# A change to a kernel

A Trainium2 kernel in raw Bass. Each change is traced through the code before it is run; then its result is given, and at the end why.

## The inputs

From the reference program:

~~~python
D_MODEL = 2048
BATCH = 1
SEQ = 512
DEPTH = 2
CHUNK = 64
Q_BLOCK = 2 * CHUNK
N_A = (DEPTH + 1) // 2
N_B = DEPTH - N_A
D_RNN = 5 * D_MODEL // 4
LRU_BLOCKS = 10
LRU_BW = D_RNN // LRU_BLOCKS
CONV_W = 4
LRU_C = 8.0
N_HEADS = 16
HEAD_DIM = 128
D_ATTN = N_HEADS * HEAD_DIM
EPS = 1e-6
kernel_name = "hawk_stickbreak_yoco_trunk"
_drawn_inputs = setup_inputs
def setup_inputs(seed: int = 0) -> dict:
    key = jax.random.key(seed)
    ks = jax.random.split(key, 20)
    def nrm(k, shape, scale):
        return jax.random.normal(k, shape, jnp.float32) * scale
    x = nrm(ks[0], (BATCH, SEQ, D_MODEL), 1.0)
    a_norm = 1.0 + nrm(ks[1], (N_A, D_MODEL), 0.01)
    a_w_in = nrm(ks[2], (N_A, D_MODEL, 2 * D_RNN), D_MODEL ** -0.5)
    a_conv_w = nrm(ks[3], (N_A, CONV_W, D_RNN), CONV_W ** -0.5)
    a_conv_b = nrm(ks[4], (N_A, D_RNN), 0.01)
    a_w_r = nrm(ks[5], (N_A, LRU_BLOCKS, LRU_BW, LRU_BW), LRU_BW ** -0.5)
    a_b_r = nrm(ks[6], (N_A, D_RNN), 0.01)
    a_w_i = nrm(ks[7], (N_A, LRU_BLOCKS, LRU_BW, LRU_BW), LRU_BW ** -0.5)
    a_b_i = nrm(ks[8], (N_A, D_RNN), 0.01)
    u = jax.random.uniform(ks[9], (N_A, D_RNN), jnp.float32, minval=0.9, maxval=0.999)
    a_root = u ** (1.0 / LRU_C)
    a_lambda = jnp.log(a_root) - jnp.log1p(-a_root)
    a_w_out = nrm(ks[10], (N_A, D_RNN, D_MODEL), D_RNN ** -0.5)
    kv_norm = 1.0 + nrm(ks[11], (D_MODEL,), 0.01)
    w_kv = nrm(ks[12], (D_MODEL, 2 * D_ATTN), D_MODEL ** -0.5)
    b_norm = 1.0 + nrm(ks[13], (N_B, D_MODEL), 0.01)
    b_w_in = nrm(ks[14], (N_B, D_MODEL, 2 * D_ATTN), D_MODEL ** -0.5)
    b_w_out = nrm(ks[15], (N_B, D_ATTN, D_MODEL), D_ATTN ** -0.5)
    final_norm = 1.0 + nrm(ks[16], (D_MODEL,), 0.01)
    return {
        "x": x, "a_norm": a_norm, "a_w_in": a_w_in, "a_conv_w": a_conv_w,
        "a_conv_b": a_conv_b, "a_w_r": a_w_r, "a_b_r": a_b_r, "a_w_i": a_w_i,
        "a_b_i": a_b_i, "a_lambda": a_lambda, "a_w_out": a_w_out,
        "kv_norm": kv_norm, "w_kv": w_kv, "b_norm": b_norm, "b_w_in": b_w_in,
        "b_w_out": b_w_out, "final_norm": final_norm,
    }
def setup_inputs(seed=0):
    import zlib
    import numpy as np
    out = dict(_drawn_inputs(seed))
    spreads = {}
    factors = {'a_norm': 8.0,
     'a_b_r': 8.0,
     'a_b_i': 8.0,
     'kv_norm': 8.0,
     'b_norm': 8.0,
     'final_norm': 5.808}
    for name, (base, spread) in spreads.items():
        noise = np.random.default_rng([zlib.crc32(name.encode()), seed]).standard_normal(out[name].shape)
        drawn = base * np.exp(spread * noise) if base else spread * noise
        out[name] = __import__('jax').numpy.asarray(drawn.astype(out[name].dtype))
    for name, factor in factors.items():
        out[name] = (out[name] * factor).astype(out[name].dtype)
    return out
~~~

## The kernel

This version passes the check below. Parts that the changes do not touch are left out, as marked.

~~~python
from contextlib import ExitStack
import concourse.bass as bass
from concourse import mybir
F32 = mybir.dt.float32
F32R = mybir.dt.float32r
ACT = mybir.ActivationFunctionType
ALU = mybir.AluOpType
AX = mybir.AxisListType
P = 128
S = 512
D = 2048
R = 2560
KD = D // P
KR = R // P
TT = S // P
HEADS = 16
PAIRS = HEADS // 2
BLOCKS = 10
EPS = 1e-6
LRU_C = 8.0
SCALE = float(P) ** -0.5
RING = 4
# ... lines 23 to 34 stand in the diff
GAIN_ROWS, A_ROWS, B_ROWS = (C_GA, KD), (0, C_BI), (C_BI, C_GA - C_BI)
X_CHUNKS = (0, 2, 4, 8, 12, 16)
FULL_GROUPS, U_HALF, U_LAST = 3, 48, 56
Z_AT = {3: (4, 0), 2: (5, 0), 0: (5, 384), 1: (6, 0)}
WT_AT = {0: (4, 0), 1: (5, 0), 3: (5, 384), 2: (6, 0)}
W_OFF = {0: 0, 1: 128, 2: 384, 3: 768}
K_OFF = {0: 0, 1: 129, 2: 386, 3: 771}
WT_OFF = {0: 0, 1: 512, 3: 896, 2: 1024}
# ... lines 43 to 48 stand in the diff
    with ExitStack() as ctx:
        def sb(name, shape, dt=F32, scope=ctx):
            return scope.enter_context(nc.sbuf_tensor(name, shape, dt))
        def gap(name, size, scope=ctx):
            sb(name, [P, size // 4], F32, scope)
        def sem(name):
            return ctx.enter_context(nc.semaphore(name))
        ident = sb("ident", [P, P])
        ones = sb("ones", [P, P])
        cT = sb("cT", [P, NC])
# ... lines 59 to 63 left out
        rs_tok = sb("rs_tok", [P, TT])
# ... lines 65 to 67 left out
        rb = sb("rb", [P, S])
        stage = sb("stage", [P, RING, 512])
        w_hi = sb("w_hi", [P, RING, 512], F32R)
        w_lo = sb("w_lo", [P, RING, 512], F32R)
        x_hi = sb("x_hi", [P, KD, S], F32R)
        x_lo = sb("x_lo", [P, KD, S], F32R)
        with ExitStack() as mem12:
            y_hi = sb("y_hi", [P, KR, S], F32R, mem12)
            y_lo = sb("y_lo", [P, KR, S], F32R, mem12)
# ... lines 77 to 81 left out
            with ExitStack() as mem1:
# ... lines 83 to 85 left out
                gate = sb("gate", [P, 2, S], F32, mem1)
                rbuf = sb("rbuf", [P, 2, S], F32, mem1)
                tbuf = sb("tbuf", [P, 2, S], F32, mem1)
                abuf = sb("abuf", [P, 2, S], F32, mem1)
                xbp = sb("xbp", [P, 2, S + 4], F32, mem1)
            with ExitStack() as mem2:
# ... lines 92 to 97 stand in the diff
            x1_f = sb("x1_f", [P, 4, S], F32, mem34)
            with ExitStack() as mem3:
                q_hi = sb("q_hi", [P, 2, S], F32R, mem3)
                q_lo = sb("q_lo", [P, 2, S], F32R, mem3)
                k_hi = sb("k_hi", [P, 2, S], F32R, mem3)
                k_lo = sb("k_lo", [P, 2, S], F32R, mem3)
                v_hi = sb("v_hi", [P, TT, 2 * P], F32R, mem3)
                v_lo = sb("v_lo", [P, TT, 2 * P], F32R, mem3)
                sg = sb("sg", [P, 2, S], F32, mem3)
                kf = sb("kf", [P, 2, S], F32, mem3)
# ... lines 108 to 118 left out
        ps = [ctx.enter_context(nc.psum_tensor(f"ps{b}", [P, S], F32)) for b in range(8)]
# ... lines 120 to 124 left out
        hi_ready = sem("hi_ready")
        lo_ready = sem("lo_ready")
        w_used = sem("w_used")
# ... lines 128 to 141 left out
        rb_ready = sem("rb_ready")
# ... lines 143 to 164 left out
        x1_lo_ready = sem("x1_lo_ready")
        acc_step = sem("acc_step")
        stat_ready = sem("stat_ready")
        g_taken = sem("g_taken")
        g_sig = sem("g_sig")
        sg_ready = sem("sg_ready")
# ... lines 171 to 176 stand in the diff
        sig_ready = sem("sig_ready")
        stick_ready = sem("stick_ready")
        wgt_masked = sem("wgt_masked")
        wgt_ready = sem("wgt_ready")
        wt_turned = sem("wt_turned")
        wt_hi_ready = sem("wt_hi_ready")
        wt_lo_ready = sem("wt_lo_ready")
        pv_done = sem("pv_done")
        o_f = sem("o_f")
        o_hi_ready = sem("o_hi_ready")
        o_lo_ready = sem("o_lo_ready")
# ... lines 188 to 192 left out
        rs_ready = sem("rs_ready")
        scaled_a = sem("scaled_a")
        scaled_b = sem("scaled_b")
        stored = sem("stored")
        def f(ap):
            return ap.bitcast(F32)
# ... lines 199 to 212 stand in the diff
            def load(src, j, first, u):
                if not first:
                    sp.wait_ge(lo_ready, u - RING + 1)
                dst = stage[:, j % RING, :]
                if src.shape[0] == 2 * P:
                    dst = dst.rearrange("p (k c) -> p k c", k=2)
                    src = src.rearrange("(k p) c -> p k c", p=P)
                sp.dma_start(dst, src).then_inc(stage_full[j % RING], 16)
            def at(col, width=256):
                return bass.ds(col if isinstance(col, int) else sp.snap(col), width)
            def src1(n, j):
                j = j % 18
                if j >= 16:
                    w = a_w_r if j == 16 else a_w_i
# ... lines 227 to 233 stand in the diff
                sp.dma_start(dst[first:first + src.shape[0], :], src).then_inc(signal, 16)
            def load_x(c):
                a, b = P * X_CHUNKS[c], P * X_CHUNKS[c + 1]
                sp.dma_start(xraw[:, :, a:b], x_v[:, :, a:b]).then_inc(x_in[c], 16)
# ... lines 238 to 253 left out
            for j in range(RING, N1):
                load(src1(j // 18, j), j, False, U1 + j)
            with sp.Fori(1, B1) as it:
                for j in range(N1):
                    load(src1(it * 2 + j // 18, j), j, False, it * N1 + (U1 + j))
            with sp.Fori(0, B2) as it:
                for j in range(N2):
# ... lines 261 to 269 stand in the diff
                    src = b_w_out[0, P * k:P * k + P, 512 * c:512 * c + 512]
                else:
                    k, c = 2 * (j % 8), 6 + (j - U_HALF) // 8
                    src = b_w_out[0, P * k:P * k + 2 * P, 256 * c:256 * c + 256]
                load(src, j, False, U4 + j)
                if j == 14:
                    sp.wait_ge(o_lo_ready, 1 + HEADS)
                    g_row = final_norm.rearrange("(a n) -> a n", a=1)
                    sp.dma_start(g_fin[:, :], g_row.to_broadcast([P, D])).then_inc(g_fin_in, 16)
            o_v = out.rearrange("b (t p) n -> (b t) p n", p=P)
            for t in range(TT):
                for half, scaled in ((1, scaled_b), (0, scaled_a)):
                    sp.wait_ge(scaled, t + 1)
                    c = D // 2 * half
                    sp.dma_start(o_v[t, :, c:c + D // 2], x2[:, t, c:c + D // 2]).then_inc(stored, 16)
            sp.wait_ge(stored, 16 * 2 * TT)
        @block.tensor
        def _(pe):
            def product(dst, a_hi, a_lo, b_hi, b_lo, start, stop, check=True):
                for n, (a, b) in enumerate(((a_hi, b_hi), (a_hi, b_lo), (a_lo, b_hi))):
                    mm = pe.matmul(dst, a, b, start=start and n == 0, stop=stop and n == 2,
                                   skip_group_check=not check)
                return mm
            def unit_t(j, u, bank, m_hi, m_lo, k0, k_end):
                pe.wait_ge(lo_ready, u + 1)
                s = j % RING
                for kk in range(2):
                    for m in range(2):
                        c = 256 * kk + P * m
                        mm = product(ps[bank + m][:, :], w_hi[:, s, c:c + P], w_lo[:, s, c:c + P],
                                     m_hi[:, k0 + kk, :], m_lo[:, k0 + kk, :],
                                     k0 + kk == 0, k0 + kk == k_end - 1)
                mm.then_inc(w_used, 1)
# ... lines 303 to 315 left out
            def spread(nth):
                pe.wait_ge(diag_ready, nth)
                pe.matmul(ps[4][:, :], ones[:, :], diag[:, :, :].rearrange("p t n -> p (t n)"),
                          start=True, stop=True).then_inc(rs_spread, 1)
            def unit1(it, j):
                u = it * N1 + (U1 + j)
                b, jj = j // 18, j % 18
# ... lines 323 to 345 left out
            with pe.Fori(0, B1 - 1) as it:
                for j in range(TURN, N1 + TURN):
                    unit1(it, j)
            for j in range(TURN, N1):
                unit1(B1 - 1, j)
            with pe.Fori(0, B2) as it:
                for j in range(N2):
# ... lines 353 to 377 stand in the diff
                    mm = product(ps[bank][:, c:c + n], q_hi[:, h, P * i:P * i + P], q_lo[:, h, P * i:P * i + P],
# ... lines 379 to 386 stand in the diff
                        mm = pe.transpose(ps[bank][:, c + P * (i - k):c + P * (i - k) + P],
# ... lines 388 to 434 stand in the diff
                                   is_transpose=True, start=m == 0, stop=False, skip_group_check=True)
                return mm
            def unit4(j):
                if j < U_HALF:
                    k, c, heads, n = j % KD, j // KD, 1, 4
                else:
                    k, c, heads, n = 2 * (j % 8), FULL_GROUPS, 2, 2
                if c == 0:
                    pe.wait_ge(o_lo_ready, 1 + k + 1)
                if k == 0:
                    pe.wait_ge(x1_f_ready, 4 * c + n)
                pe.wait_ge(lo_ready, U4 + j + 1)
                s, w = j % RING, 512 // heads
                for kk in range(heads):
# ... lines 449 to 455 stand in the diff
                        mm = product(ps[4 * (c % 2) + t][:, 0:w], o_hi[:, k + kk, P * t:P * t + P],
                                     o_lo[:, k + kk, P * t:P * t + P], w_hi[:, s, w * kk:w * kk + w],
                                     w_lo[:, s, w * kk:w * kk + w], False, k + kk == KD - 1, check=False)
                mm.then_inc(w_used, 1)
            def last_columns():
                pe.wait_ge(x1_f_ready, KD)
                for t in range(TT):
                    add_x1(ps[t], t, KD - 2, 2)
                    for j in range(8):
                        if t == 0:
                            pe.wait_ge(lo_ready, U4 + U_LAST + j + 1)
                        hi_w, lo_w = (last_hi, last_lo) if j < 4 else (w_hi, w_lo)
                        for kk in range(2):
                            k, c = 2 * j + kk, 256 * kk
                            mm = product(ps[t][:, 0:256], o_hi[:, k, P * t:P * t + P], o_lo[:, k, P * t:P * t + P],
# ... lines 471 to 477 stand in the diff
        @block.scalar
        def _(act):
            def split_hi(phase, j, slot):
# ... lines 481 to 486 stand in the diff
                nc.scalar.activation(w_hi[:, slot, 256:512], stage[:, slot, 256:512], ACT.Identity,
                                     scale=cT[:, col + 1:col + 2]).then_inc(hi_ready, 1)
            def hi(phase, j, u):
                act.wait_ge(stage_full[u % RING], 16 * (u // RING + 1))
                if u >= RING:
                    act.wait_ge(w_used, u - RING + 1)
                split_hi(phase, j, u % RING)
            def hi_at(phase, n, base, it, last, q):
                ph, j, off = ahead(phase, n, last, q)
                slot = off % RING
                first = base + off - slot
                act.wait_ge(stage_full[slot], it * (4 * n) + (4 * first + 16))
                act.wait_ge(w_used, it * n + (base + off - RING + 1))
                split_hi(ph, j, slot)
            def x_parts(a, b):
                for k in range(a, b):
                    act.wait_ge(x_turned, k + 1)
                    nc.scalar.copy(x_hi[:, k, :], ps[4 + k % 4][:, :]).then_inc(x_hi_ready, 1)
# ... lines 505 to 524 left out
            def work1(it, pos):
# ... lines 526 to 535 left out
                if pos in range(18, 26) or pos in range(36, 44):
# ... lines 537 to 548 left out
                    if rel == 1:
# ... lines 550 to 553 left out
                        for m in range(2):
                            nc.scalar.activation(abuf[:, m, :], rbuf[:, m, :], ACT.Exp,
                                                 scale=c_neg[:, bass.ds(t0 + m, 1)]).then_inc(a_ready, 1)
# ... lines 557 to 575 left out
            def work2(it, pos):
                for b in range(2):
                    if pos == 10 * b + 11:
                        for m in range(2):
                            act.wait_ge(res_step, it * 8 + (4 * b + m + 3))
                            act.wait_ge(acc_step, it * 4 + (2 * b + m + 1))
# ... lines 582 to 584 left out
            def body2(it, last):
                for q in range(N2):
                    hi_at(2, N2, U2, it, last, q)
                    work2(it, q + LOOK)
                    if last and q + LOOK == 26:
                        act.wait_ge(sqrt_in, 2)
                        nc.scalar.activation(small[:, 1, :], small[:, 1, :], ACT.Sqrt).then_inc(sqrt_out, 1)
# ... lines 592 to 644 stand in the diff
            def square(bank, w, t, c, nth):
                act.wait_ge(x2_taken, nth)
                nc.scalar.activation(bank[:, 0:w], bank[:, 0:w], ACT.Square,
                                     accum_out=ss5[:, t, c:c + 1]).then_inc(x2_sq, 1)
            def squares(c):
                for t in range(TT):
                    square(ps[4 * (c % 2) + t], 512 if c < FULL_GROUPS else 256, t, c, TT * c + t + 1)
            for u in range(AHEAD, N4):
                act.wait_ge(stage_full[u % RING], 16 * ((U4 + u) // RING + 1))
                if u < U_LAST:
                    act.wait_ge(w_used, U4 + u - RING + 1)
                    split_hi(4, u, u % RING)
                elif u < U_LAST + 4:
                    nc.scalar.activation(last_hi[:, u % RING, :], stage[:, u % RING, :],
                                         ACT.Copy).then_inc(hi_ready, 1)
                else:
                    act.wait_ge(w_used, U4 + u - 8 + 1)
# ... lines 662 to 665 left out
            act.wait_ge(lo_ready, UEND)
            for t in range(TT):
# ... lines 668 to 672 left out
                act.wait_ge(rs_ready, 3 + t)
                nc.scalar.activation(x2[:, t, 0:D // 2], x2[:, t, 0:D // 2], ACT.Identity,
                                     scale=rs_tok[:, t:t + 1]).then_inc(scaled_a, 1)
        @block.vector
        def _(dve):
# ... lines 678 to 681 left out
                dve.wait_ge(dve_small, own[0])
            def lo(phase, j, slot, u):
                dve.wait_ge(hi_ready, u + 1)
                col = gain_column(phase, j)
# ... lines 686 to 691 stand in the diff
                nc.vector.scalar_tensor_tensor(w_lo[:, slot, 256:512], stage[:, slot, 256:512],
                                               cT[:, col + 1:col + 2], f(w_hi[:, slot, 256:512]),
                                               ALU.mult, ALU.subtract).then_inc(lo_ready, 1)
            def lo_at(phase, n, base, it, last, q):
                ph, j, off = ahead(phase, n, last, q)
                lo(ph, j, off % RING, it * n + (base + off))
            def rsqrt(total, mean, root, tmp, dst, nth, meanwhile=None):
# ... lines 699 to 706 left out
                nc.vector.tensor_tensor(dst, root, tmp, ALU.mult).then_inc(rs_ready, 1)
                dve.wait_ge(rs_ready, nth)
# ... lines 709 to 712 left out
            def take_rb(nth):
                dve.wait_ge(rs_spread, nth)
                nc.vector.tensor_copy(rb[:, :], ps[4][:, :]).then_inc(rb_ready, 1)
                dve.wait_ge(rb_ready, nth)
# ... lines 717 to 762 left out
            def work1(it, pos):
                for b in range(2):
# ... lines 765 to 805 left out
                    if rel == 22:
# ... lines 807 to 811 left out
                        for m in range(2):
                            dve.wait_ge(u_ready, t0 + (m + 1))
                            nc.vector.tensor_tensor_scan(rbuf[:, m, :], abuf[:, m, :], tbuf[:, m, :], 0.0,
                                                         ALU.mult, ALU.add).then_inc(h_ready, 1)
                    if rel == 23:
                        for m in range(2):
                            dve.wait_ge(h_ready, t0 + (m + 1))
                            nc.vector.tensor_tensor(gate[:, m, :], rbuf[:, m, :], gate[:, m, :],
                                                    ALU.mult).then_inc(y_ready, 1)
# ... lines 821 to 829 left out
            def work2(it, pos):
                for b in range(2):
                    if pos == 10 * b + 10:
                        dve.wait_ge(w_used, it * N2 + (U2 + 10 * b + 10))
                        for part in range(2):
# ... lines 835 to 841 stand in the diff
                                    dve.wait_ge(res_step, it * 8 + (4 * b + m + 1))
                                    ins = nc.vector.tensor_tensor(x1[:, m:m + 1, :], x1[:, m:m + 1, :],
                                                                  f(x_lo[:, tile, :]), ALU.add)
                                ins.then_inc(res_step, 1)
                    if pos == 10 * b + 12:
                        for m in range(2):
                            tile = bass.ds(it * 4 + (2 * b + m), 1)
                            dve.wait_ge(x1_hi_ready, it * 4 + (2 * b + m + 1))
                            nc.vector.tensor_tensor(x_lo[:, tile, :], x1[:, m:m + 1, :], f(x_hi[:, tile, :]),
                                                    ALU.subtract).then_inc(x1_lo_ready, 1)
            def body2(it, last):
                for q in range(N2):
                    lo_at(2, N2, U2, it, last, q)
                    work2(it, q + LOOK)
                    if last and q + LOOK == 26:
                        dve.wait_ge(stat_ready, 1)
                        rsqrt(ps[5][:, 0:TT], small[:, 0, :], small[:, 1, :], small[:, 2, :], rs_tok[:, :], 2)
                        diagonals()
# ... lines 860 to 932 stand in the diff
            def take(bank, t, c, w):
                nc.vector.tensor_tensor(x2[:, t, c:c + w], bank[:, 0:w], g_fin[:, c:c + w],
                                        ALU.mult).then_inc(x2_taken, 1)
            for u in range(AHEAD, N4):
                if U_LAST <= u < U_LAST + 4:
                    dve.wait_ge(hi_ready, U4 + u + 1)
                    nc.vector.tensor_tensor(last_lo[:, u % RING, :], stage[:, u % RING, :],
                                            f(last_hi[:, u % RING, :]), ALU.subtract).then_inc(lo_ready, 1)
                else:
                    lo(4, u, u % RING, U4 + u)
                if u in (20, 36, 52):
# ... lines 944 to 946 left out
                    dve.wait_ge(w_used, U4 + KD * (c + 1))
                    for t in range(TT):
                        take(ps[4 * (c % 2) + t], t, 512 * c, 512)
            dve.wait_ge(w_used, U4 + U_LAST)
# ... lines 951 to 1044 left out
~~~

## The check

Each version is built for the chip and then run in the instruction-level simulator with its race detector on. The run must end, and the outputs must be finite and agree with the reference within bounds. A version can fail by a data race, a semaphore race, a deadlock, NaN or inf, wrong values, a read of memory that it has not written, or a refusal by the build. The simulator fills memory that was never written with NaN and refuses most reads of bytes that still belong to an earlier tile. The race detector takes semaphore waits and drains, with what follows from them, as order. Queue order serves between TensorE's matmuls and transposes, except in the row-tile case below; on another engine it does not order a compute instruction's write after an earlier compute instruction's read, whatever the distance. It also counts as data races, when nothing orders them, two engines on one PSUM bank and 32-partition quadrant, reads included; two matmuls from different row tiles of one tiling mode into one bank and quadrant; and two Pool instructions in which different Q7 cores both read or both write the same 16 partitions, the cores being counted from each operand's start partition. A wait on an engine's compute instruction covers its earlier compute instructions. Most reads of SBUF or PSUM bytes last written under another tensor's name are refused, padding included.

## Change 1, to the kernel above

~~~diff
--- before.py
+++ after.py
@@ -23,12 +23,13 @@
 AHEAD = 12
 LOOK = AHEAD - RING
 TURN = 10
-N1, N2, N3, N4 = 36, 20, 32, 64
-B1, B2, B3 = BLOCKS // 2, KD // 4, PAIRS
+N1, N2, NV, N3, N4 = 36, 20, 16, 24, 64
+B1, B2, BV, B3 = BLOCKS // 2, KD // 4, TT, PAIRS // 2
 U1 = 0
 U2 = U1 + N1 * B1
-U3 = U2 + N2 * B2
-U4 = U3 + N3 * B3
+UV = U2 + N2 * B2
+U3 = UV + NV * BV
+U4 = U3 + N3 * PAIRS
 UEND = U4 + N4
 C_CONV, C_CB, C_BR, C_BI, C_LAM, C_GKV, C_GB, C_GA = 0, 80, 100, 120, 140, 160, 176, 192
 NC = 208
@@ -43,6 +44,8 @@
 BANK_COLS = ((4, 0, 512), (5, 512, 512), (6, 1024, 256))
 I_ORDER = (3, 2, 0, 1)
 LINE_GAP = 192
+V_STORE, V_LOAD = 9, 18
+NEXT = {1: 2, 2: "v", "v": 3, 3: 4}
 LOG1P_TERMS = (1 / 17, 1 / 15, 1 / 13, 1 / 11, 1 / 9, 1 / 7, 1 / 5, 1 / 3)
 def build(nc, x, a_norm, a_w_in, a_conv_w, a_conv_b, a_w_r, a_b_r, a_w_i, a_b_i, a_lambda, a_w_out,
           kv_norm, w_kv, b_norm, b_w_in, b_w_out, final_norm, out):
@@ -92,6 +95,8 @@
                 x1 = sb("x1", [P, 2, S], F32, mem2)
                 sq = sb("sq", [P, 2, S], F32, mem2)
                 acc = sb("acc", [P, S], F32, mem2)
+        with ExitStack() as memv:
+            v_f = sb("v_f", [P, 2, TT, 512], F32, memv)
         with ExitStack() as mem34:
             o_hi = sb("o_hi", [P, HEADS, S], F32R, mem34)
             o_lo = sb("o_lo", [P, HEADS, S], F32R, mem34)
@@ -171,6 +176,9 @@
         qk_f = sem("qk_f")
         qk_hi_ready = sem("qk_hi_ready")
         qk_lo_ready = sem("qk_lo_ready")
+        v_taken = sem("v_taken")
+        v_stored = sem("v_stored")
+        v_in = sem("v_in")
         v_hi_ready = sem("v_hi_ready")
         v_lo_ready = sem("v_lo_ready")
         z_ready = sem("z_ready")
@@ -199,14 +207,19 @@
         def gain_column(phase, j):
             if phase == 1:
                 return C_GA + 2 * (j % 18 % 8) if j % 18 < 16 else None
+            if phase == "v":
+                return C_GKV + j % KD
             if phase == 3:
-                return (C_GB if j // 8 < 2 else C_GKV) + 2 * (j % 8)
+                return (C_GKV if j // 8 % 3 == 1 else C_GB) + 2 * (j % 8)
             return None
+        def bank3(half, j):
+            return 2 * ((3 * half + j // 8) % 2)
         def ahead(phase, n, last, q):
             u = q + AHEAD
             if u < n or not last:
                 return phase, u % n, u
-            return phase + 1, u - n, u
+            return NEXT[phase], u - n, u
+        v_scratch = nc.dram_tensor("v_scratch", (S, D), F32).ap().rearrange("(t p) n -> p t n", p=P)
         block = ctx.enter_context(nc.Block())
         @block.sync
         def _(sp):
@@ -227,7 +240,7 @@
                     return w[0, at(n, 1), :, :].rearrange("a r c -> (a r) c")
                 return a_w_in[0, 256 * (j % 8):256 * (j % 8) + 256, at(n * 256 + (j // 8) * R)]
             def src3(p, j):
-                w, half = ((b_w_in[0], 1), (b_w_in[0], 0), (w_kv, 0), (w_kv, 1))[j // 8]
+                w, half = ((b_w_in[0], 0), (w_kv, 0), (b_w_in[0], 1))[j // 8]
                 w = w.rearrange("r (n c) -> n r c", c=256)
                 return w[at(p + half * PAIRS, 1), 256 * (j % 8):256 * (j % 8) + 256, :].rearrange("n r c -> (n r) c")
             def rows_of(dst, first, src, signal):
@@ -261,9 +274,30 @@
                     rows = 256 * (j % 10)
                     load(a_w_out[0, rows:rows + 256, at(it * 512 + 256 * (j // 10))], j, False,
                          it * N2 + (U2 + j))
-            with sp.Fori(0, B3) as it:
+            def v_store(c):
+                for t in range(TT):
+                    sp.wait_ge(v_taken, TT * c + t + 1)
+                    sp.dma_start(v_scratch[:, t, 512 * c:512 * c + 512], v_f[:, c % 2, t, :]).then_inc(v_stored, 16)
+            def v_load(p):
+                sp.dma_start(f(v_lo[:, :, :]), v_scratch[:, :, at(p * (2 * P), 2 * P)]).then_inc(v_in, 16)
+            for c in range(BV):
+                for j in range(NV):
+                    load(w_kv[P * j:P * j + P, D + 512 * c:D + 512 * c + 512], j, False, UV + NV * c + j)
+                    if c and j == V_STORE:
+                        v_store(c - 1)
+            for j in range(N3):
+                load(src3(0, j), j, False, U3 + j)
+                if j == V_STORE:
+                    v_store(BV - 1)
+                if j == V_LOAD:
+                    sp.wait_ge(v_stored, 16 * TT * BV)
+                    v_load(0)
+            with sp.Fori(1, PAIRS) as it:
                 for j in range(N3):
                     load(src3(it, j), j, False, it * N3 + (U3 + j))
+                    if j == V_LOAD:
+                        sp.wait_ge(pv_done, it * 2)
+                        v_load(it)
             for j in range(N4):
                 if j < U_HALF:
                     k, c = j % KD, j // KD
@@ -353,25 +387,39 @@
                     jj = j % 10
                     if j < 10:
                         pe.wait_ge(y_lo_ready, 1 + 2 * jj + 2)
-                    unit_t(j, it * N2 + (U2 + j), 2 * (j // 10), y_hi, y_lo, 2 * jj, KR)
-            def proj3(j, u):
-                if j < 24:
-                    unit_t(j, u, 2 * (j // 8 % 2), x_hi, x_lo, 2 * (j % 8), KD)
-                    return
+                    unit_t(j, it * N2 + (U2 + j), 4 * (j // 10), y_hi, y_lo, 2 * jj, KR)
+            def unit_v(c, j):
+                u = UV + NV * c + j
+                if c == 0:
+                    pe.wait_ge(x1_lo_ready, j + 1)
+                elif j == 0 and c == 1:
+                    pe.wait_ge(rb_ready, 2)
+                elif j == 0:
+                    pe.wait_ge(v_taken, TT * (c - 1))
                 pe.wait_ge(lo_ready, u + 1)
                 s = j % RING
-                for kk in range(2):
-                    k = 2 * (j % 8) + kk
-                    for t in range(TT):
-                        mm = product(ps[2 + t // 2][:, 256 * (t % 2):256 * (t % 2) + 256],
-                                     x_hi[:, k, P * t:P * t + P], x_lo[:, k, P * t:P * t + P],
-                                     w_hi[:, s, 256 * kk:256 * kk + 256], w_lo[:, s, 256 * kk:256 * kk + 256],
-                                     k == 0 and t % 2 == 0, k == KD - 1, check=False)
+                for t in range(TT):
+                    mm = product(ps[4 * (c % 2) + t][:, :], x_hi[:, j, P * t:P * t + P], x_lo[:, j, P * t:P * t + P],
+                                 w_hi[:, s, :], w_lo[:, s, :], j == 0, j == KD - 1)
                 mm.then_inc(w_used, 1)
-            def scores(p, h):
-                pe.wait_ge(qk_lo_ready, p * 4 + 4)
+            for c in range(BV):
+                for j in range(NV):
+                    if c == 0 and j == 6:
+                        pe.wait_ge(acc_step, 2 + KD)
+                        for t in range(TT):
+                            mm = pe.matmul(ps[5][:, t:t + 1], acc[:, P * t:P * t + P], ones[:, 0:1],
+                                           start=True, stop=True)
+                        mm.then_inc(stat_ready, 1)
+                    if c == 0 and j == TURN:
+                        spread(2)
+                    unit_v(c, j)
+            def proj3(it, half, j):
+                u = it * (2 * N3) + (U3 + N3 * half + j)
+                unit_t(j, u, bank3(half, j % N3), x_hi, x_lo, 2 * (j % 8), KD)
+            def scores(it, half, h):
+                pe.wait_ge(qk_lo_ready, it * 8 + (4 * half + 4))
                 if h == 1:
-                    pe.wait_ge(wt_lo_ready, p * 6 + 3)
+                    pe.wait_ge(wt_lo_ready, it * 12 + (6 * half + 3))
                 for i in I_ORDER:
                     bank, c = Z_AT[i]
                     n = P * (i + 1)
@@ -379,8 +427,8 @@
                                  k_hi[:, h, 0:n], k_lo[:, h, 0:n], True, True, check=False)
                     if i != 2:
                         mm.then_inc(z_ready, 1)
-            def turn_weights(p, h):
-                pe.wait_ge(wgt_ready, p * 8 + (4 * h + 4))
+            def turn_weights(it, half, h):
+                pe.wait_ge(wgt_ready, it * 16 + (8 * half + 4 * h + 4))
                 for k in (0, 1, 3, 2):
                     bank, c = WT_AT[k]
                     for i in range(k, TT):
@@ -388,47 +436,39 @@
                                           wgt[:, W_OFF[i] + P * k:W_OFF[i] + P * k + P], ident[:, :])
                     if k != 1:
                         mm.then_inc(wt_turned, 1)
-            def values(p, h):
-                pe.wait_ge(wt_lo_ready, p * 6 + (3 * h + 3))
-                pe.wait_ge(v_lo_ready, p * 4 + 4)
+            def values(it, half, h):
+                pe.wait_ge(wt_lo_ready, it * 12 + (6 * half + 3 * h + 3))
+                pe.wait_ge(v_lo_ready, it * 2 + (half + 1))
                 if h == 1:
-                    pe.wait_ge(o_f, p * 2 + 1)
+                    pe.wait_ge(o_f, it * 4 + (2 * half + 1))
                 for k in range(TT):
                     a, n = WT_OFF[k], S - P * k
                     mm = product(ps[7][:, P * k:S], v_hi[:, k, P * h:P * h + P], v_lo[:, k, P * h:P * h + P],
                                  wt_hi[:, a:a + n], wt_lo[:, a:a + n], k == 0, k == TT - 1, check=False)
                 mm.then_inc(pv_done, 1)
+            def pair_rest(it, half, next_unit):
+                for j in range(TURN, N3 + TURN):
+                    if j == 18:
+                        scores(it, half, 0)
+                    if j == 22:
+                        turn_weights(it, half, 0)
+                    if j == 24:
+                        scores(it, half, 1)
+                    if j == 26:
+                        values(it, half, 0)
+                    if j == 28:
+                        turn_weights(it, half, 1)
+                    if j == 30:
+                        values(it, half, 1)
+                    if j < N3:
+                        proj3(it, half, j)
+                    else:
+                        next_unit(j - N3)
             for j in range(TURN):
-                if j < 8:
-                    pe.wait_ge(x1_lo_ready, 2 * j + 2)
-                if j == 6:
-                    pe.wait_ge(acc_step, 2 + KD)
-                    for t in range(TT):
-                        mm = pe.matmul(ps[5][:, t:t + 1], acc[:, P * t:P * t + P], ones[:, 0:1],
-                                       start=True, stop=True)
-                    mm.then_inc(stat_ready, 1)
-                proj3(j, U3 + j)
-            spread(2)
-            def pair_rest(p, next_unit):
-                for j in range(TURN, N3 + TURN):
-                    if j == 26:
-                        scores(p, 0)
-                    if j == 30:
-                        turn_weights(p, 0)
-                    if j == 32:
-                        scores(p, 1)
-                    if j == 34:
-                        values(p, 0)
-                    if j == 36:
-                        turn_weights(p, 1)
-                    if j == 38:
-                        values(p, 1)
-                    if j < 32:
-                        proj3(j, p * N3 + (U3 + j))
-                    else:
-                        next_unit(j - 32)
+                proj3(0, 0, j)
             with pe.Fori(0, B3 - 1) as it:
-                pair_rest(it, lambda j: proj3(j, it * N3 + (U3 + N3 + j)))
+                pair_rest(it, 0, lambda j: proj3(it, 1, j))
+                pair_rest(it, 1, lambda j: proj3(it, 0, 2 * N3 + j))
             def add_x1(bank, t, k0, n):
                 for m in range(n):
                     mm = pe.matmul(bank[:, P * m:P * m + P], x1_f[:, (k0 + m) % 4, P * t:P * t + P], ident[:, :],
@@ -449,7 +489,7 @@
                     for t in range(TT):
                         if k + kk == 0:
                             if c == 0 and t == 2:
-                                pe.wait_ge(v_lo_ready, 4 * PAIRS)
+                                pe.wait_ge(g_taken, 2 * PAIRS)
                             turned = add_x1(ps[4 * (c % 2) + t], t, 4 * c, n)
                             if n == 4 and t == TT - 1:
                                 turned.then_inc(x1_f_used, 1)
@@ -471,7 +511,8 @@
                                          hi_w[:, j % 4, c:c + 256], lo_w[:, j % 4, c:c + 256],
                                          False, k == KD - 1, check=False)
                     mm.then_inc(tile_done, 1)
-            pair_rest(B3 - 1, unit4)
+            pair_rest(B3 - 1, 0, lambda j: proj3(B3 - 1, 1, j))
+            pair_rest(B3 - 1, 1, unit4)
             for j in range(TURN, U_LAST):
                 unit4(j)
             last_columns()
@@ -481,6 +522,10 @@
                 col = gain_column(phase, j)
                 if col is None:
                     nc.scalar.activation(w_hi[:, slot, :], stage[:, slot, :], ACT.Copy).then_inc(hi_ready, 1)
+                    return
+                if phase == "v":
+                    nc.scalar.activation(w_hi[:, slot, :], stage[:, slot, :], ACT.Identity,
+                                         scale=cT[:, col:col + 1]).then_inc(hi_ready, 1)
                     return
                 nc.scalar.activation(w_hi[:, slot, 0:256], stage[:, slot, 0:256], ACT.Identity,
                                      scale=cT[:, col:col + 1])
@@ -592,53 +637,67 @@
             with act.Fori(0, B2 - 1) as it:
                 body2(it, False)
             body2(B2 - 1, True)
-            def sticks(p, h, tiles):
+            def bodyv(c):
+                for q in range(NV):
+                    hi_at("v", NV, UV, c, c == BV - 1, q)
+                    if q + LOOK == NV:
+                        act.wait_ge(w_used, UV + NV * (c + 1))
+                        if c == 0:
+                            act.wait_ge(rs_ready, 2)
+                        if c >= 2:
+                            act.wait_ge(v_stored, 16 * TT * (c - 1))
+                        for t in range(TT):
+                            nc.scalar.activation(v_f[:, c % 2, t, :], ps[4 * (c % 2) + t][:, :], ACT.Identity,
+                                                 scale=rs_tok[:, t:t + 1]).then_inc(v_taken, 1)
+            for c in range(BV):
+                bodyv(c)
+            def sticks(it, half, h, tiles):
                 for i in tiles:
                     bank, c = Z_AT[i]
                     n = P * (i + 1)
-                    act.wait_ge(z_ready, p * 6 + (3 * h + bank - 3))
+                    act.wait_ge(z_ready, it * 12 + (6 * half + 3 * h + bank - 3))
                     nc.scalar.activation(keep[:, K_OFF[i]:K_OFF[i] + n], ps[bank][:, c:c + n], ACT.Sigmoid,
                                          scale=-SCALE).then_inc(sig_ready, 1)
                     nc.scalar.activation(wgt[:, W_OFF[i]:W_OFF[i] + n], ps[bank][:, c:c + n], ACT.Sigmoid,
                                          scale=SCALE).then_inc(sig_ready, 1)
-            def turned_hi(p, h):
+            def turned_hi(it, half, h):
                 for n, (bank, a, w) in enumerate(BANK_COLS):
-                    act.wait_ge(wt_turned, p * 6 + (3 * h + n + 1))
+                    act.wait_ge(wt_turned, it * 12 + (6 * half + 3 * h + n + 1))
                     nc.scalar.copy(wt_hi[:, a:a + w], ps[bank][:, 0:w]).then_inc(wt_hi_ready, 1)
-            def out_hi(p, h):
-                act.wait_ge(o_f, p * 2 + (h + 1))
-                nc.scalar.copy(o_hi[:, bass.ds(p * 2 + h, 1), :], kf[:, h:h + 1, :]).then_inc(o_hi_ready, 1)
-            def work3(p, pos):
-                if pos == 8:
+            def out_hi(it, half, h):
+                act.wait_ge(o_f, it * 4 + (2 * half + h + 1))
+                nc.scalar.copy(o_hi[:, bass.ds(it * 4 + (2 * half + h), 1), :],
+                               kf[:, h:h + 1, :]).then_inc(o_hi_ready, 1)
+            def work3(it, half, pos):
+                for at, (dst, c) in ((8, (q_hi, 0)), (15, (k_hi, 2))):
+                    if pos == at:
+                        for m in range(2):
+                            act.wait_ge(qk_f, it * 8 + (4 * half + c + m + 1))
+                            nc.scalar.copy(dst[:, m, :], kf[:, m, :]).then_inc(qk_hi_ready, 1)
+                if pos == 20:
+                    act.wait_ge(v_in, it * 32 + (16 * half + 16))
+                    nc.scalar.copy(v_hi[:, :, :], f(v_lo[:, :, :])).then_inc(v_hi_ready, 1)
+                if pos in (17, 23):
+                    sticks(it, half, pos // 23, (3, 2))
+                if pos in (18, 24):
+                    sticks(it, half, pos // 24, (0, 1))
+                if pos == 24:
+                    act.wait_ge(qk_lo_ready, it * 8 + (4 * half + 4))
                     for m in range(2):
-                        act.wait_ge(g_taken, p * 2 + (m + 1))
-                        act.wait_ge(o_lo_ready, p * 2 + 1)
+                        act.wait_ge(g_taken, it * 4 + (2 * half + m + 1))
                         nc.scalar.activation(kf[:, m, :], sg[:, m, :], ACT.Sigmoid).then_inc(g_sig, 1)
-                for at, (dst, c) in ((15, (q_hi, 0)), (23, (k_hi, 2))):
-                    if pos == at:
-                        for m in range(2):
-                            act.wait_ge(qk_f, p * 4 + (c + m + 1))
-                            nc.scalar.copy(dst[:, m, :], kf[:, m, :]).then_inc(qk_hi_ready, 1)
-                if pos == 31:
-                    act.wait_ge(w_used, p * N3 + (U3 + N3))
-                    for t in range(TT):
-                        nc.scalar.activation(v_hi[:, t, :], ps[2 + t // 2][:, 256 * (t % 2):256 * (t % 2) + 256],
-                                             ACT.Identity, scale=rs_tok[:, t:t + 1]).then_inc(v_hi_ready, 1)
-                if pos in (25, 31):
-                    sticks(p, pos // 31, (3, 2))
-                if pos in (26, 32):
-                    sticks(p, pos // 32, (0, 1))
-                if pos in (29, 35):
-                    turned_hi(p, pos // 35)
-                if pos in (34, 38):
-                    out_hi(p, pos // 38)
-            def body3(p, last):
-                for q in range(N3):
-                    if q + LOOK == 23:
-                        work3(p, q + LOOK)
-                    hi_at(3, N3, U3, p, last, q)
-                    if q + LOOK != 23:
-                        work3(p, q + LOOK)
+                if pos in (21, 27):
+                    turned_hi(it, half, pos // 27)
+                if pos in (26, 30):
+                    out_hi(it, half, pos // 30)
+            def body3(it, last):
+                for half in range(2):
+                    for q in range(N3):
+                        if q + LOOK == 15:
+                            work3(it, half, q + LOOK)
+                        hi_at(3, 2 * N3, U3, it, last, N3 * half + q)
+                        if q + LOOK != 15:
+                            work3(it, half, q + LOOK)
             with act.Fori(0, B3 - 1) as it:
                 body3(it, False)
             body3(B3 - 1, True)
@@ -686,6 +745,11 @@
                 if col is None:
                     nc.vector.tensor_tensor(w_lo[:, slot, :], stage[:, slot, :], f(w_hi[:, slot, :]),
                                             ALU.subtract).then_inc(lo_ready, 1)
+                    return
+                if phase == "v":
+                    nc.vector.scalar_tensor_tensor(w_lo[:, slot, :], stage[:, slot, :], cT[:, col:col + 1],
+                                                   f(w_hi[:, slot, :]), ALU.mult,
+                                                   ALU.subtract).then_inc(lo_ready, 1)
                     return
                 nc.vector.scalar_tensor_tensor(w_lo[:, slot, 0:256], stage[:, slot, 0:256], cT[:, col:col + 1],
                                                f(w_hi[:, slot, 0:256]), ALU.mult, ALU.subtract)
@@ -835,7 +899,7 @@
                             for m in range(2):
                                 tile = bass.ds(it * 4 + (2 * b + m), 1)
                                 if part == 0:
-                                    sums = ps[2 * b + m][:, :].rearrange("p (a n) -> p a n", a=1)
+                                    sums = ps[4 * b + m][:, :].rearrange("p (a n) -> p a n", a=1)
                                     ins = nc.vector.tensor_tensor(x1[:, m:m + 1, :], sums,
                                                                   f(x_hi[:, tile, :]), ALU.add)
                                 else:
@@ -860,73 +924,80 @@
             with dve.Fori(0, B2 - 1) as it:
                 body2(it, False)
             body2(B2 - 1, True)
-            take_rb(2)
+            for c in range(BV):
+                for q in range(NV):
+                    lo_at("v", NV, UV, c, c == BV - 1, q)
+                    if c == 0 and q + LOOK == 12:
+                        take_rb(2)
             dve.wait_ge(mask_made, 3)
-            def sticks(p, h, tiles):
+            def sticks(it, half, h, tiles):
                 for i in tiles:
                     n, idx = P * (i + 1), I_ORDER.index(i)
                     a, w = K_OFF[i], W_OFF[i]
-                    dve.wait_ge(sig_ready, p * 16 + (8 * h + 2 * idx + 2))
+                    dve.wait_ge(sig_ready, it * 32 + (16 * half + 8 * h + 2 * idx + 2))
                     back = keep[:, a + n - 1::-1] if a == 0 else keep[:, a + n - 1:a - 1:-1]
                     nc.vector.tensor_tensor_scan(back, back, masked[:, S - 1:S - 1 - n if n < S else None:-1], 1.0,
                                                  ALU.mult, ALU.max).then_inc(stick_ready, 1)
                 for i in tiles:
                     n, idx = P * (i + 1), I_ORDER.index(i)
                     a, w = K_OFF[i], W_OFF[i]
-                    dve.wait_ge(stick_ready, p * 8 + (4 * h + idx + 1))
-                    dve.wait_ge(wgt_masked, p * 8 + (4 * h + idx + 1))
+                    dve.wait_ge(stick_ready, it * 16 + (8 * half + 4 * h + idx + 1))
+                    dve.wait_ge(wgt_masked, it * 16 + (8 * half + 4 * h + idx + 1))
                     nc.vector.tensor_tensor(wgt[:, w:w + n], wgt[:, w:w + n], keep[:, a + 1:a + 1 + n],
                                             ALU.mult).then_inc(wgt_ready, 1)
-            def turned_lo(p, h):
+            def turned_lo(it, half, h):
                 for n, (bank, a, w) in enumerate(BANK_COLS):
-                    dve.wait_ge(wt_hi_ready, p * 6 + (3 * h + n + 1))
+                    dve.wait_ge(wt_hi_ready, it * 12 + (6 * half + 3 * h + n + 1))
                     nc.vector.tensor_tensor(wt_lo[:, a:a + w], ps[bank][:, 0:w], f(wt_hi[:, a:a + w]),
                                             ALU.subtract).then_inc(wt_lo_ready, 1)
-            def out_f(p, h):
-                dve.wait_ge(pv_done, p * 2 + (h + 1))
-                dve.wait_ge(qk_lo_ready, p * 4 + 4)
+            def out_f(it, half, h):
+                dve.wait_ge(pv_done, it * 4 + (2 * half + h + 1))
+                dve.wait_ge(sg_ready, it * 4 + (2 * half + h + 1))
                 nc.vector.tensor_tensor(kf[:, h, :], ps[7][:, :], sg[:, h, :], ALU.mult).then_inc(o_f, 1)
-            def work3(p, pos):
-                if pos == 8:
-                    dve.wait_ge(w_used, p * N3 + (U3 + 8))
+            def take_gate(it, half):
+                dve.wait_ge(w_used, it * (2 * N3) + (U3 + N3 * half + 24))
+                for m in range(2):
+                    nc.vector.tensor_tensor(sg[:, m, :], ps[bank3(half, 16) + m][:, :], rb[:, :],
+                                            ALU.mult).then_inc(g_taken, 1)
+            def work3(it, half, pos):
+                for at, c in ((8, 0), (15, 2)):
+                    if pos == at:
+                        bank = bank3(half, 4 * c)
+                        dve.wait_ge(w_used, it * (2 * N3) + (U3 + N3 * half + 4 * c + 8))
+                        if c == 0:
+                            dve.wait_ge(o_lo_ready, it * 4 + (2 * half + 1))
+                        else:
+                            dve.wait_ge(qk_lo_ready, it * 8 + (4 * half + 2))
+                        for m in range(2):
+                            nc.vector.tensor_tensor(kf[:, m, :], ps[bank + m][:, :], rb[:, :],
+                                                    ALU.mult).then_inc(qk_f, 1)
+                if pos == 20:
+                    dve.wait_ge(v_hi_ready, it * 2 + (half + 1))
+                    nc.vector.tensor_tensor(v_lo[:, :, :], f(v_lo[:, :, :]), f(v_hi[:, :, :]),
+                                            ALU.subtract).then_inc(v_lo_ready, 1)
+                if pos in (18, 24):
+                    sticks(it, half, pos // 24, (3, 2))
+                if pos in (19, 25):
+                    sticks(it, half, pos // 25, (0, 1))
+                if pos == 25:
                     for m in range(2):
-                        nc.vector.tensor_tensor(sg[:, m, :], ps[m][:, :], rb[:, :], ALU.mult).then_inc(g_taken, 1)
-                if pos == 9:
-                    for m in range(2):
-                        dve.wait_ge(g_sig, p * 2 + (m + 1))
+                        dve.wait_ge(g_sig, it * 4 + (2 * half + m + 1))
                         nc.vector.tensor_tensor(sg[:, m, :], sg[:, m, :], kf[:, m, :],
                                                 ALU.mult).then_inc(sg_ready, 1)
-                for at, bank, c in ((15, 2, 0), (23, 0, 2)):
-                    if pos == at:
-                        dve.wait_ge(w_used, p * N3 + (U3 + at + 1))
-                        if c == 0:
-                            dve.wait_ge(sg_ready, p * 2 + 2)
-                        else:
-                            dve.wait_ge(qk_lo_ready, p * 4 + 2)
-                        for m in range(2):
-                            nc.vector.tensor_tensor(kf[:, m, :], ps[bank + m][:, :], rb[:, :],
-                                                    ALU.mult).then_inc(qk_f, 1)
-                if pos == 31:
-                    for t in range(TT):
-                        dve.wait_ge(v_hi_ready, p * 4 + (2 * (t // 2) + 2))
-                        v_sums = ps[2 + t // 2][:, 256 * (t % 2):256 * (t % 2) + 256]
-                        nc.vector.scalar_tensor_tensor(v_lo[:, t, :], v_sums, rs_tok[:, t:t + 1], f(v_hi[:, t, :]),
-                                                       ALU.mult, ALU.subtract).then_inc(v_lo_ready, 1)
-                if pos in (26, 32):
-                    sticks(p, pos // 32, (3, 2))
-                if pos in (27, 33):
-                    sticks(p, pos // 33, (0, 1))
-                if pos in (29, 35):
-                    turned_lo(p, pos // 35)
-                if pos in (34, 38):
-                    out_f(p, pos // 38)
-            def body3(p, last):
-                for q in range(N3):
-                    if q + LOOK == 23:
-                        work3(p, q + LOOK)
-                    lo_at(3, N3, U3, p, last, q)
-                    if q + LOOK != 23:
-                        work3(p, q + LOOK)
+                if pos in (21, 27):
+                    turned_lo(it, half, pos // 27)
+                if pos in (26, 30):
+                    out_f(it, half, pos // 30)
+            def body3(it, last):
+                for half in range(2):
+                    for q in range(N3):
+                        if q + LOOK == 15:
+                            work3(it, half, q + LOOK)
+                        if q + LOOK == 24:
+                            take_gate(it, half)
+                        lo_at(3, 2 * N3, U3, it, last, N3 * half + q)
+                        if q + LOOK != 15:
+                            work3(it, half, q + LOOK)
             with dve.Fori(0, B3 - 1) as it:
                 body3(it, False)
             body3(B3 - 1, True)
~~~

### Trace

1. The diff, in order.
- Constants: a V phase is added (NV=16, BV=4), N3 becomes 24, B3 becomes 4. UV=260, U3=324, U4=516. `NEXT`, `V_STORE` and `V_LOAD` are new.
- Memory and semaphores: `v_f` [P,2,4,512] in `memv`; `v_taken`, `v_stored`, `v_in`; DRAM `v_scratch`.
- SP: V weights are loaded, `v_store` and `v_load` are added, and the gate goes last in `src3`.
- PE: phase 2 banks become 4*(j//10); `unit_v` uses 4*(c%2)+t; `proj3` uses `bank3`; the stat and spread move into the V phase; attention positions move.
- ACT: split for "v", `bodyv`, `work3` positions, v_hi from v_lo.
- DVE: split for "v", `take_rb` in the V phase, `take_gate`, v_lo in place, new `kf` order.

2. Ring arithmetic. `hi_at` waits `it * (4 * n) + (4 * first + 16)`. For n=16 a slot gains 4 loads, 64 = 4*16. For n=48 it gains 12 loads, 192. The bases 260, 324 and 516 are multiples of 4. U4 = 324 + 24*8 = 516, and the PE's u = it*48+324+24*half+j agrees at it=3, half=1, j=23: 515. The counts close.

3. Phase 2 into V: banks. Does V unit 0 write bank 0 before the DVE takes phase 2's sums? Its `lo_ready` wait needs V unit 0's split, at q=8 (pos 16) of the last body2, after the take at pos 10. Banks 4 and 5 are taken at pos 20. The stat at j=6 follows lo of V unit 5 (q=13, pos 21) and an `acc_step` wait. Spread(2) writes bank 4 at j=10 after `diag_ready`. V chunk 1 waits `rb_ready` 2 before writing bank 4. Closed by those waits.

4. V chunks. c=2 rewrites banks 0..3 after `v_taken` 4, and c=3 rewrites banks 4..7 after 8. ACT drains chunk c at q=8, after `w_used` UV+16(c+1) and, for c=0, `rs_ready` 2. By then it has split unit 20, so the PE has all it needs and nothing is stuck. proj3 unit 0 (bank 0) needs hi of U3, made in c=3 at q=4, after ACT's chunk 2 drain. Closed.

5. `v_f` bytes. `v_f` is 16 KiB per partition where y_hi was; ACT first writes it after all phase 2 matmuls (the `w_used` wait). `o_hi` later covers it. Its first write waits `o_f`, hence `pv_done`, `v_lo_ready`, `v_hi_ready` and `v_in`, and SP issued that load only after `v_stored` 256, the total of all 16 stores. No stale-name read appears. The scratch read is ordered by the same total.

6. `v_f` slot reuse inside the V phase. ACT writes `v_f[:, c % 2, t, :]`. For c=2 it overwrites slot 0, which chunk 0's stores read. The guard is `act.wait_ge(v_stored, 16 * TT * (c - 1))`, that is 64. Which increments can make up 64? Chunk 0's four DMAs, issued by SP at c=1, j=9, add 64. Chunk 1's four are issued at c=2, j=9, after `v_taken` 5..8, and ACT gave those in chunk 1. SP waits for no `v_stored` between the two groups. ACT reaches its wait only after `w_used` for all 16 units of c=2, and units past j=9 are loaded only after `v_store(1)` is issued. So all eight DMAs are issued by the time of ACT's wait, adding up to 128 on one semaphore.

7. Does anything make chunk 0 finish first? The Trainium skill's DMA page says that HWDGE completion is not FIFO per issuing engine. It adds that two DMAs in flight on one semaphore let a wait pass on the later one's early increments, and asks for one semaphore per in-flight slot. Hence 64 can be met by, say, three stores of chunk 0 and one of chunk 1, with slot 0 still being read. At c=3 the wait is 128, while chunk 2's stores were issued at c=3, j=9 after `v_taken` 9..12: the same mixture. Elsewhere the kernel indexes `stage_full` by slot and `x_in` by chunk, while `stored` is awaited only at its total. The finding stands: a wait that different increments can meet, with a data race behind it.

8. `v_in` for comparison: one load per pair, the next issued after `pv_done` 2*it. That follows `v_lo_ready`, `v_hi_ready` and ACT's wait on the previous load. Only one is ever in flight, so this one is sound. The same wait covers the PE's last v_lo read.

9. Phase 3 banks. Half 0: q in 0, k in 2, gate in 0. Half 1: q in 2, k in 0, gate in 2. Unit 16 needs lo at q=4 (pos 12), after the q take at pos 8. The gate take stands before lo of unit 28, and the bank's next use is unit 32. The next half's unit 0 needs lo at q=12, after the k take at q=7. In phase 4, banks 2 and 3 wait `g_taken` 16. Closed.

10. `kf` and `sg`. The q take waits `o_lo_ready` 2*pair+1; the k take waits `qk_lo_ready` +2; ACT's sigmoid into `kf` waits `qk_lo_ready` +4; `out_f` waits `sg_ready`. `take_gate` overwrites `sg` after the previous `out_f`, ordered through `o_f`, ACT, the o_lo side and the pos 8 wait. The o_lo, q_lo and mask producers stand in left-out lines; their per-pair counts are unchanged in the printed waits.

11. Possible deadlock. turn_weights h0 (before unit 22) needs DVE pos 19, which follows lo 23 and `w_used` 20 units. scores h1 (before 24) needs pos 21: lo 25, `w_used` 22. values h1 (before 30) needs pos 27: hi 31, `w_used` 28. `take_gate` needs 24 units, all before scores h1. SP's `pv_done` wait at j=18 needs the PE only up to unit 6 of that pair. No cycle is found.

12. Operand legality. v_lo is filled through an F32 view, rounded into v_hi, then subtracted in place into an F32R output. The DMAs touch only SBUF and DRAM, and PSUM reads stay on ACT and DVE. Nothing is refused here.

13. Weighing. Ordering, banks and counts close everywhere except the shared `v_stored`. That fault does not depend on schedule as a property of the code: at c=2 and c=3 stores of two chunks are outstanding on one semaphore at an intermediate threshold. The detector would be expected to report it as a semaphore race, ahead of the byte race on `v_f`. The doubt left is whether the detector counts stores from one queue as ordered. The forecast is a semaphore race.

Verdict before the run: it fails with a semaphore race (chance of passing: 27 in 100).

### Result

The version passed the check. It also gave the right result on a Trainium2 chip.

## Why change 1 passed

A near version failed with a data race:

~~~text
RaceCondition: Single-core race (core 0)
READ(sg) without proper synchronization with prior op WRITE(sg) which is DVE instruction #923, but this READ is only synchronized with DVE instructions through #920.
Prior Instruction I-9831 : DVE TensorTensor wait:S[g_sig]>=R[DVE_tmp_9633] out=[dt.float32@sg_set:[[1024, 128], [1, 512]]] in=[dt.float32@sg_set:[[1024, 128], [1, 512]], dt.float32@kf_set:[[1024, 128], [1, 512]]] op=AluOpType.mult  update:S[sg_ready]++1
[cut]
~~~

From that version to this one:

~~~diff
--- before.py
+++ after.py
@@ -953,5 +953,11 @@
             def out_f(it, half, h):
                 dve.wait_ge(pv_done, it * 4 + (2 * half + h + 1))
+                dve.wait_ge(sg_ready, it * 4 + (2 * half + h + 1))
                 nc.vector.tensor_tensor(kf[:, h, :], ps[7][:, :], sg[:, h, :], ALU.mult).then_inc(o_f, 1)
+            def take_gate(it, half):
+                dve.wait_ge(w_used, it * (2 * N3) + (U3 + N3 * half + 24))
+                for m in range(2):
+                    nc.vector.tensor_tensor(sg[:, m, :], ps[bank3(half, 16) + m][:, :], rb[:, :],
+                                            ALU.mult).then_inc(g_taken, 1)
             def work3(it, half, pos):
                 for at, c in ((8, 0), (15, 2)):
@@ -970,9 +976,4 @@
                     nc.vector.tensor_tensor(v_lo[:, :, :], f(v_lo[:, :, :]), f(v_hi[:, :, :]),
                                             ALU.subtract).then_inc(v_lo_ready, 1)
-                if pos == 24:
-                    dve.wait_ge(w_used, it * (2 * N3) + (U3 + N3 * half + 24))
-                    for m in range(2):
-                        nc.vector.tensor_tensor(sg[:, m, :], ps[bank3(half, 16) + m][:, :], rb[:, :],
-                                                ALU.mult).then_inc(g_taken, 1)
                 if pos in (18, 24):
                     sticks(it, half, pos // 24, (3, 2))
@@ -993,4 +994,6 @@
                         if q + LOOK == 15:
                             work3(it, half, q + LOOK)
+                        if q + LOOK == 24:
+                            take_gate(it, half)
                         lo_at(3, 2 * N3, U3, it, last, N3 * half + q)
                         if q + LOOK != 15:
~~~

The easiest place to break is `sg`. `work3` at pos 25 multiplies it in place on DVE, and `out_f` at pos 26 reads it on the same queue. The change drops the old `qk_lo_ready` wait, which came after a q take that waited `sg_ready` at `p * 2 + 2`. The new `dve.wait_ge(sg_ready, it * 4 + (2 * half + h + 1))` replaces that protection.

The near version had only the `pv_done` wait. `values` at h = 0 depends on turned weights and V splits from pos 21 and earlier, so it cannot cover pos 25. The message names the prior writer, #923, which updates `sg_ready`, while the read is covered only through #920. Likely these are the second scan of `sticks` (#920, awaited by `stick_ready`), two weight products, then the `sg` product, with `out_f` at h = 0 reading. The rule is the message's, and the Trainium skill agrees: the DRAIN does not make a same-engine read-after-write safe. Moving `take_gate` is not needed for this race, and in every half but the last its bank's next writer is unit 32 in either position. In the last half the next writer is `unit4(0)`, which waits `g_taken` 16. With the take after the `lo_at` at pos 24, that split (phase 4 unit 4) waits through `hi_ready` for ACT, which waits `w_used` for `unit4(0)`: by the code a cycle, which the move removes.

`v_stored` at 64 passes the checker, likely because chunk 1's increments are ordered after chunk 0's, which the wait counts. One queue alone does not give that order, since nothing is ordered across its engines. It comes from loads issued after `v_store(0)` that are awaited in full before `v_store(1)`; the one chip result was right, which by itself proves no order.

The trace in hindsight. Step 13 went wrong. It said of `v_stored` that the fault "does not depend on schedule" and that the detector "would be expected to report it". Step 6 counts correctly: eight stores, 128 possible, a wait at 64. Step 7's example, three whole stores of chunk 0 and one of chunk 1, is wrong: on each engine the increment lands only after that engine's earlier writes, so no engine posts for the fifth store before its share of the fourth has landed. Each store spans 128 partitions and so 16 engines, each adding one. Early passage needs one engine at its fifth store while another has not posted its fourth. `v_store(0)` is issued at c = 1, j = 9, `v_store(1)` at c = 2, j = 9, and SP's `lo_ready` waits between them reach loads issued after `v_store(0)`. Those loads also use 16 engines, and ACT waits for all of their posts, each of which lands after that engine's posts for chunk 0. So the mixture does not arise, and an increment ordered after the counted ones does not race. The code did not support forecasting a semaphore race. The passing version still has this pattern; a failure from it is not run.

Step 10 gave the deciding `sg_ready` wait one clause and did not test what `pv_done` alone would cover. The recounted positions and waits in steps 2, 3, 9 and 11 hold.

To carry over. When work is moved later in a software pipeline, recheck each same-engine read after a write for a wait that reaches the new writer. When several DMAs share a semaphore at an intermediate threshold, treat the chip hazard and the checker's verdict as separate questions.
